# A change to a kernel

A Trainium2 kernel in raw Bass. Each change is traced through the code before it is run; then its result is given, and at the end why.

## The inputs

From the reference program:

~~~python
D_MODEL = 1024
BATCH = 1
SEQ = 512
DEPTH = 2
MLA_HEADS = 8
MLA_Q_LORA = 256
MLA_KV_LORA = 128
MLA_NOPE = 64
MLA_ROPE = 32
MLA_V = 64
MLA_WIDTH = MLA_HEADS * MLA_V
DIFF_HEADS = 4
DIFF_HEAD_DIM = 64
DIFF_WIDTH = DIFF_HEADS * 2 * DIFF_HEAD_DIM
DIFF_ROT = DIFF_HEAD_DIM // 4
ROPE_THETA = 500000.0
Q_BLOCK = 128
DEEPNORM_ALPHA = (2 * DEPTH) ** 0.25
DEEPNORM_BETA = (8 * DEPTH) ** -0.25
LN_EPS = 1e-5
RMS_EPS = 1e-6
IN_SPLITS = (MLA_Q_LORA, MLA_KV_LORA, MLA_ROPE, MLA_WIDTH,
             DIFF_WIDTH, DIFF_WIDTH, DIFF_WIDTH, DIFF_WIDTH, 2 * D_MODEL)
IN_COLS = sum(IN_SPLITS)
SSM_WIDTH = 512
SSM_GROUP = 16
SSM_GROUPS = SSM_WIDTH // SSM_GROUP
SSM_STATE = 64
LOG_DT_MIN = math.log(1e-3)
LOG_DT_MAX = math.log(1e-1)
ATTN_HEADS = 8
HEAD_DIM = 64
ATTN_WIDTH = ATTN_HEADS * HEAD_DIM
D_FF = 2816
FFN_RES = 0.5
N_SUB = 3
IN_WIDTH = SSM_WIDTH + 3 * ATTN_WIDTH + ATTN_HEADS + 2 * D_MODEL
_drawn_inputs = setup_inputs
def setup_inputs(seed=0):
    out = dict(first_inputs(seed))
    for name, value in second_inputs(seed + 1).items():
        if name != "x":
            out[name + "_2"] = value
    return out
def setup_inputs(seed=0):
    import zlib
    import numpy as np
    out = dict(_drawn_inputs(seed))
    spreads = {}
    factors = {'g_q': 8.0,
     'w_q_up': 3.417,
     'g_kv': 8.0,
     'w_kv_up': 3.075,
     'diff_lambda': 2.829,
     'g_diff': 8.0,
     'w_branch_a': 3.06,
     'b_merge': 8.0,
     'mod_b_2': 2.9,
     'norm_pre_2': 4.306,
     'norm_post_2': 5.621,
     'ssm_a_re_2': 200.0,
     'ssm_a_im_2': 65.64,
     'ssm_log_dt_2': 80.832,
     'ssm_b_re_2': 118.52,
     'ssm_b_im_2': 114.736,
     'ssm_c_re_2': 126.632,
     'ssm_c_im_2': 125.856}
    for name, (base, spread) in spreads.items():
        noise = np.random.default_rng([zlib.crc32(name.encode()), seed]).standard_normal(out[name].shape)
        drawn = base * np.exp(spread * noise) if base else spread * noise
        out[name] = __import__('jax').numpy.asarray(drawn.astype(out[name].dtype))
    for name, factor in factors.items():
        out[name] = (out[name] * factor).astype(out[name].dtype)
    return out
~~~

## The kernel

This version passes the check below. Parts that the changes do not touch are left out, as marked.

~~~python
import math
import numpy as np
import concourse.bass as bass
from concourse import mybir
from contextlib import ExitStack
F32 = mybir.dt.float32
F32R = mybir.dt.float32r
ALU = mybir.AluOpType
ACT = mybir.ActivationFunctionType
AX = mybir.AxisListType
P = 128
D = 1024
T = 512
DEPTH = 2
KT = D // P
TT = T // P
HA, QL, KVL, NOPE, ROPE, VH = 8, 256, 128, 64, 32, 64
# ... lines 18 to 23 left out
ALPHA = (2 * DEPTH) ** 0.25
LN_EPS, RMS_EPS, DIFF_EPS = 1e-5, 1e-6, 1e-5
C_KV = QL
C_KR = QL + KVL
C_GA = C_KR + ROPE
C_QD = C_GA + AW
C_KD = C_QD + DW
C_VD = C_KD + DW
C_GB = C_VD + DW
C_G = C_GB + DW
RING = 4
BLK = 1024
SW, SG, SN, SP_ = 512, 16, 16, 64
# ... lines 37 to 43 left out
NSUB = 3
MODC = NSUB * 3 * D
CH = 8
NC = T // CH
class Count:
    def __init__(self, sem):
        self.sem, self.n = sem, 0
    def mark(self, ins):
        ins.then_inc(self.sem, 1)
        self.n = self.n + 1
    def done(self, eng, ins):
        self.mark(ins)
        eng.wait_ge(self.sem, self.n)
def rotary_table(rot, places, offsets):
    half = rot // 2
# ... lines 59 to 79 left out
class Ring:
    def __init__(self, raw, hi, lo):
        self.raw, self.hi, self.lo = raw, hi, lo
    def signals(self, sem):
        own = Ring(self.raw, self.hi, self.lo)
        own.load = [sem(f"w_load{s}") for s in range(RING)]
        own.hi_done, own.lo_done, own.used = sem("w_hi_done"), sem("w_lo_done"), sem("w_used")
        return own
class Signals:
    def __init__(self, nc, ctx, ring, tag):
        self.nc, self.ctx, self.tag, self.sems = nc, ctx, tag, []
        self.ring = ring.signals(self.sem)
        self.evac = [self.sem(f"evacuated{b}") for b in range(8)]
        self.x_ready = self.sem("x_split")
    def sem(self, name):
        self.sems.append(self.ctx.enter_context(self.nc.semaphore(name + self.tag)))
        return self.sems[-1]
# ... lines 97 to 120 left out
def values(nc, pe, ring, b0, xh, xl, out, after=None):
# ... lines 122 to 142 left out
        last = nc.tensor.matmul(out[r, 0:P], weight, x[:, g * P:(g + 1) * P], start=start, stop=stop)
# ... lines 144 to 147 left out
        last = nc.tensor.matmul(out[:, g * P:(g + 1) * P], one_row, r, start=True, stop=True)
# ... lines 149 to 151 left out
        last = nc.tensor.matmul(out[:, t * P:(t + 1) * P], r[:, t:t + 1].broadcast_to([P, P]), ident, start=True, stop=True)
    return last
def first_block(nc, block, mem, consts, own, prev, after, bank, xT, xh, xl, l, w_in, g_q, w_q_up, g_kv, w_kv_up,
                diff_lambda, g_diff, w_branch_a, w_branch_b, b_merge, w_out, ln_gamma, ln_beta,
                lam_dram, c, mod_w, mod_cols, x_dram, tables, big):
    ident, rot_a, rot_d, rope_dram, ones, eps = consts
    ring, evac, s_x, sem = own.ring, own.evac, own.x_ready, own.sem
    V_GQ, V_GKV, V_GD, V_BM, V_LG, V_LB, V_C, NV = 0, 2, 3, 4, 20, 28, 36, 44
# ... lines 160 to 162 left out
    cs = mem("cs", [P, KT], F32)
# ... lines 164 to 175 left out
    VA = mem("VA", [P, TT, AW], F32)
    VD = mem("VD", [P, TT, DW], F32)
    QD = mem("QD", [P, HD, T], F32)
    KD = mem("KD", [P, HD, T], F32)
    SG = mem("SG", [P, 2 * TT, T], F32)
# ... lines 181 to 184 left out
    cnh = mem("cnh", [P, 3, T], F32R, over="SG")
    cnl = mem("cnl", [P, 3, T], F32R, over="SG", skip=4 * 3 * T)
    lat_r = mem("lat_r", [P, 8], F32, over="vrow")
    head_r = mem("head_r", [P, 4 * HD], F32, over="vrow", skip=32)
    newton = mem("newton", [P, 8], F32, over="vrow", skip=32 + 16 * HD)
# ... lines 190 to 194 left out
    YAl = mem("YAl", [P, 4, T], F32R, over="QT", skip=4 * 4 * T)
# ... lines 196 to 198 left out
    NG1 = KT // 2
    G1 = [mem(f"G1_{m}", [P, T], F32, over="KTr", skip=8 * T * m) for m in range(NG1)] + [PX[0], PX[2]] * 2
    G2 = [mem(f"G2_{m}", [P, T], F32, over="KTr", skip=8 * T * m + 4 * T) for m in range(NG1)] + [PX[1], PX[3]] * 2
    MH = [mem(f"MH{m}", [P, T], F32R, **(dict(over="KTr", skip=8 * T * m + 4 * T) if m < NG1 else
                                         dict(over="VD", skip=4 * T * (m - NG1)))) for m in range(KT)]
    ML = [mem(f"ML{m}", [P, T], F32R, **(dict(over="KTr", skip=8 * T * m) if m < NG1 else
                                         dict(over="PTr1", skip=4 * T * (m - NG1)))) for m in range(KT)]
    mraw = [mem(f"m_raw{i}", [P, 1024], F32, over=o, skip=4096 * k) for i, (o, k) in enumerate(
# ... lines 207 to 212 stand in the diff
    s_vec, s_vect, s_cols = sem("vectors_in"), sem("vectors_turned"), sem("vectors_ready")
    s_tab, s_set, s_xturn, s_xhi, s_high = (sem(x) for x in ("tables_in", "constants_set", "x_turned", "x_high", "next_high"))
    s_row = [sem(f"x_in{i}") for i in range(4)]
    s_sq, s_sums, s_std, s_cn = sem("squares"), sem("sums"), sem("std_ready"), sem("latent_split")
    s_rotated, s_rot, s_kr, s_krb = sem("swapped"), sem("rotary_ready"), sem("k_rope"), sem("k_rope_spread")
    s_th = sem("tanh_ready")
    s_sc, s_nm, s_p, s_tr, s_att = (sem(x) for x in ("scores", "negmax", "probs", "turned", "attended"))
    s_ya, s_yb, s_m, s_lsum = sem("y_a_split"), sem("y_b_split"), sem("merged_split"), sem("lambda_sum")
    s_lexp, s_stat = sem("lambda_exp"), sem("ln_stat")
    s_dev, s_lsq, s_sqd = sem("deviation"), sem("ln_square_taken"), sem("diff_square")
    s_norm, s_final = sem("normalised"), sem("ln_out")
    s_up, s_rope = sem("latent_up"), sem("rotary_tables")
# ... lines 225 to 230 stand in the diff
    B_BB = B_T + 3
    B_OUT = B_BB + NG1 + 1 + 4 * (KT - NG1 - 1)
    B_END = B_OUT + KT
    UPW = [QL // P * 384, QL // P * 384, 512, 512]
    def filler(n):
        if n < B_GB:
            return "ga", n - B_GA
        if n < B_F:
            return "gb", n - B_GB
        if n < B_T:
            return ("g1", "ba", "g2")[(n - B_F) % 3], (n - B_F) // 3
        if n < B_BB:
            return ("g1", "g2", "ba")[n - B_T], NG1
        if n <= B_BB + NG1:
            return "bb", n - B_BB
        if n < B_OUT:
            m, what = divmod(n - B_BB - NG1 - 1, 4)
            return ("g1", "g2", "ba", "bb")[what], NG1 + 1 + m
        return "out", n - B_OUT
    def width(n):
# ... lines 251 to 277 stand in the diff
        turn[label] = (b, used[b])
        used[b] += 1
    if prev is None:
        for i in range(KT):
# ... lines 282 to 304 left out
        hold(("r", 12 + s), 4 + s)
    for q in ("va", "vd", "ga"):
        for s in range(4):
# ... lines 308 to 313 stand in the diff
        hold(("t", j), 3 + j % 2)
        if j % (2 * TT) == 0:
            hold(("o", j // (2 * TT)), 5 + j // (2 * TT) % 2)
# ... lines 317 to 322 left out
    turns = {n: [g for g in range(NGR) if turned_after[g] == n] for n in range(B_VD, B_END)}
    order = []
    for j in range(ND):
        h, q = divmod(j - 8, TT)
        if j >= 8 and q == 0:
            order.append(("sumd", h))
        if j >= 8 and q == 1:
            order.append(("rootd", h))
        order.append(filler(B_GB + j))
        if j:
            order += [("mod", g) for g in turns[B_GB + j]]
    for i, label in enumerate(order):
        hold(label, 5 + 2 * (i % 2))
    order = [("sumd", 2), filler(B_T), ("rootd", 2), ("sumd", 3), filler(B_T + 1), ("rootd", 3)]
    order += [("mod", g) for g in turns[B_T]]
    for n in range(B_T + 2, B_OUT):
        order.append(filler(n))
        order += [("mod", g) for g in turns[n]]
# ... lines 341 to 344 left out
    for label, b in ((("mod", NGR - 5), 4), (("mod", NGR - 4), 5), (("out", 4), 6), (("mod", NGR - 3), 7), (("out", 5), 4),
                     (("mod", NGR - 2), 5), (("out", 6), 6), (("out", 7), 7), (("mod", NGR - 1), 4), ("near", 0), ("mean", 1), ("square", 2),
# ... lines 347 to 352 left out
    def free(pe, label):
# ... lines 354 to 356 left out
        elif prev is not None:
# ... lines 358 to 361 left out
    def read(ins, label):
        return ins.then_inc(evac[turn[label][0]], 1)
# ... lines 364 to 372 left out
    mw = mod_w[bass.ds(l, 1)].rearrange("a (k p) c -> p (a k) c", p=P)
    assert MODC == (KT + 1) * 1024
    @block.sync
    def _(sp):
        def source(n):
            if n < B_UP:
                first = ([0, P, 2 * P, C_KR - NOPE] + [C_QD + m * P for m in range(4)] + [C_KD + m * P for m in range(4)])[n]
                return w[:, :, first:first + P]
            if n < B_VD:
                b = n - B_UP
                return qup[:, :, b * 384:(b + 1) * 384] if b < 2 else kvup[:, :, (b - 2) * NOPE:(b - 1) * NOPE]
            if n < B_GA:
                b = n - B_VD
                return w[:, 2 * b:2 * b + 2, C_VD:C_VD + DW]
            kind, m = filler(n)
            ap, first = {"ga": (w, C_GA), "gb": (w, C_GB), "g1": (w, C_G), "g2": (w, C_G + D),
                         "ba": (wba, 0), "bb": (wbb, 0), "out": (wo, 0)}[kind]
            return ap[:, :, first + m * P:first + (m + 1) * P]
# ... lines 391 to 397 stand in the diff
            elif i < FIRST_CH:
                sp.wait_ge(ring.used, B_VD)
            elif slot < 7:
                sp.wait_ge(s_att, HA)
            else:
                sp.wait_ge(s_ya, 4)
            if slot in (3, 4) and i >= FIRST_CH:
# ... lines 405 to 410 stand in the diff
                part = slice(i * 256, i * 256 + 256)
                sp.dma_start(rows[:, :, part], x_dram.rearrange("(t p) d -> p t d", p=P)[:, :, part]).then_inc(s_row[i], 16)
        for n in range(B_END):
            if n < RING and prev is not None:
                sp.wait_ge(prev.ring.lo_done, prev.end + n - (RING - 1))
            if n == B_QD:
                if prev is not None:
                    sp.wait_ge(prev.s_spread, prev.spreads)
                for i, (ap, a) in enumerate(((g_q, V_GQ), (g_kv, V_GKV), (g_diff, V_GD), (b_merge, V_BM),
                                             (ln_gamma, V_LG), (ln_beta, V_LB), (c, V_C))):
                    k = ap.shape[1] // P
                    row = ap if ap is c else ap[bass.ds(l, 1)]
                    sp.dma_start(vrow[a:a + k, :], row.rearrange("a (k c) -> (a k) c", c=P)).then_inc(s_vec, 16)
                sp.dma_start(lp[0:1, :], diff_lambda[bass.ds(l, 1)].rearrange("a m d -> a (m d)")).then_inc(s_vec, 16)
                sp.dma_start(lamc[:, :], lam_dram[bass.ds(l, 1)].rearrange("a p c -> (a p) c")).then_inc(s_vec, 16)
            if n == 2 * RING:
# ... lines 427 to 432 stand in the diff
            fetch(sp, ring, n, n % 4, source(n))
        for i in range(NCH):
            if load_at[i] == B_END:
                modulation(i)
    @block.gpsimd
    def _(pool):
        if prev is None:
            for i, v in enumerate((1 / QL, 1 / P, 1 / D, 1.0)):
                nc.gpsimd.memset(ones[:, i, :], v).then_inc(s_set, 1)
            for i, v in enumerate((RMS_EPS, DIFF_EPS, LN_EPS)):
                nc.gpsimd.memset(eps[:, i:i + 1], v).then_inc(s_set, 1)
        for n in range(B_END):
            if n < RING and prev is not None:
# ... lines 446 to 448 left out
    def _(pe):
# ... lines 450 to 452 left out
        def product(out, n, s, kt, x, x_lo, wait=None, m=P):
            wh, wl = weights(n, s)
            for k in range(kt):
                if wait is not None:
# ... lines 457 to 460 left out
        if prev is None:
# ... lines 462 to 477 left out
                    last.then_inc(ring.used, 1)
        product(free(pe, ("lat", 3)), 3, 3, KT, xh, xl).then_inc(ring.used, 1)
        pe.wait_ge(s_vec, 16 * 9)
# ... lines 481 to 491 stand in the diff
            nc.tensor.matmul(out[rows, :], rot[rows, rows], src, start=True, stop=True).then_inc(s_rotated, 1)
        for s in range(4):
            n = B_QD + s
            product(free(pe, ("qd", s)), n, s, KT, xh, xl).then_inc(ring.used, 1)
            if s == 0:
                pe.wait_ge(s_sq, 3)
                b = free(pe, "sum_lat")
                token_sums(nc, b, (sq[:, 0, :], sq[:, 1, :]), ones[:, 0, 0:1])
                token_sums(nc, b[:, 4:8], (sq[:, 2, :],), ones[:, 1, 0:1]).then_inc(s_sums, 1)
# ... lines 501 to 545 left out
        def mod_turns(n):
            for g in turns[n]:
                mod_turn(g)
# ... lines 549 to 557 left out
        for n in range(B_GA, B_GB):
            fill(n)
            mod_turns(n)
# ... lines 561 to 574 left out
        def attend_a(i, keys):
# ... lines 576 to 582 left out
            for k in keys:
                for side in range(2):
                    h, r = 2 * p + side, slice(side * VH, side * VH + VH)
                    ins = nc.tensor.matmul(out[r, c], VA[:, k, h * VH:(h + 1) * VH], PTr[side][:, k, c],
                                           start=k == 0, stop=k == TT - 1)
                    if k == q == TT - 1:
# ... lines 589 to 596 stand in the diff
            turn_probs(("t", j), PX[j % 4])
            if j >= 2:
                attend_a(j // 2 - 1, (0, 1) if j % 2 == 0 else (2, 3))
        def scores_d(j):
# ... lines 601 to 607 left out
        def attend_d(h, k):
# ... lines 609 to 612 left out
            ins = nc.tensor.matmul(out[:, :], VD[:, k, h * P:(h + 1) * P], PTr[h % 2][:, k, :],
                                   start=k == 0, stop=k == TT - 1)
            if k == TT - 1:
                ins.then_inc(s_att, 1)
# ... lines 617 to 619 left out
        def sums_d(h):
            out = free(pe, ("sumd", h))
            pe.wait_ge(s_sqd, h + 1)
            token_sums(nc, out, (sqd[:, h, :],), ones[:, 1, 0:1]).then_inc(s_sums, 1)
# ... lines 624 to 627 left out
        for j in range(ND):
# ... lines 629 to 639 left out
            fill(B_GB + j)
            if j:
                mod_turns(B_GB + j)
# ... lines 643 to 645 left out
        fill(B_T)
        root_d(HD - 2)
        sums_d(HD - 1)
        fill(B_T + 1)
        root_d(HD - 1)
        mod_turns(B_T)
        for n in range(B_T + 2, B_OUT):
# ... lines 653 to 669 stand in the diff
                eng.wait_ge(s_dev, m + 1)
            else:
                wait_read(eng, ("out", m))
        def tile_sums(m):
            total, square = ((free(pe, x) if m == 0 else held(x)) for x in ("mean", "square"))
            deviated(pe, m)
            last = packed_sums(nc, total, xT[:, m, :], ones[:, 2, 0:32], m == 0, m == KT - 1)
# ... lines 677 to 679 left out
            packed_sums(nc, square, lnq[m % 4][:, :], ones[:, 2, 0:32], m == 0, m == KT - 1).then_inc(
                s_stat if m == KT - 1 else s_lsq, 1)
        for m in range(4, KT):
            n = B_OUT + m
            wh, wl = weights(n, n % 4)
            out = free(pe, ("out", m))
            for k in range(KT):
                if m == 4 and k == 2:
                    nc.tensor.matmul(free(pe, "near"), ones[:, 1, :], xT[:, 0, :], start=True, stop=True).then_inc(s_stat, 1)
                cc = slice(k * P, (k + 1) * P)
                last = mm3(nc, out, wh[:, cc], wl[:, cc], MH[k][:, :], ML[k][:, :], k == 0, k == KT - 1)
            last.then_inc(ring.used, 1)
            mod_turns(n)
# ... lines 693 to 699 left out
    def _(act):
# ... lines 701 to 723 left out
        nc.scalar.activation(cs[:, :], vcol[:, V_C:V_C + KT], ACT.Tanh, scale=0.5).then_inc(s_ctanh, 1)
# ... lines 725 to 748 left out
        act.wait_ge(ring.used, B_VD + 4)
# ... lines 750 to 752 left out
        for s in range(4):
            act.wait_ge(ring.used, B_GA + s + 1)
            nc.scalar.activation(SG[:, s, :], held(("ga", s))[:, :], ACT.Tanh, scale=0.5).then_inc(s_th, 1)
# ... lines 756 to 767 left out
        act.wait_ge(s_mused, FIRST_CH)
        act.wait_ge(s_mturn, FIRST_CH // 4)
# ... lines 770 to 788 left out
        def gate(n):
            kind, m = filler(n)
            act.wait_ge(ring.used, n + 1)
            if kind == "gb":
                nc.scalar.activation(SG[:, 4 + m, :], held((kind, m))[:, :], ACT.Tanh, scale=0.5).then_inc(s_th, 1)
            if kind in ("g1", "g2"):
                if m >= NG1:
                    act.wait_ge(s_tr, NA + ND)
                if m >= NG1 + 2:
                    act.wait_ge(s_m, m - 1)
                i = KT * (kind == "g2") + m
# ... lines 800 to 805 stand in the diff
                exp_d(j + 1)
            h, q = divmod(j, TT)
            if q == 0:
# ... lines 809 to 814 left out
            gate(B_GB + j)
        root_of(HD - 2)
        take_head(HD - 1)
        gate(B_T)
        root_of(HD - 1)
        for n in range(B_T + 1, B_OUT + 4):
            gate(n)
        nc.scalar.activation(lexp[:, 0:1], eps[:, 0:1], ACT.Sqrt)
        def hi_next(n):
            if after is not None:
# ... lines 825 to 837 left out
        for m in range(KT):
            act.wait_ge(s_norm, m + 1)
            nc.scalar.activation(xT[:, m, :], xT[:, m, :], ACT.Identity, bias=vcol[:, V_LB + m:V_LB + m + 1]).then_inc(s_final, 1)
            if after is not None:
# ... lines 842 to 846 left out
    def _(dve):
        step = Count(s_dve)
        V = nc.vector
# ... lines 850 to 862 left out
        V.tensor_reduce(lsum[:, :], lprod[:, :, :], AX.X, ALU.add).then_inc(s_lsum, 1)
        wait_read(dve, "vec")
        V.tensor_scalar(half_b[:, :], vcol[:, V_BM:V_BM + 16], 0.5, None, ALU.mult).then_inc(s_cols, 1)
        V.tensor_tensor(gdl[:, :], vcol[:, V_GD:V_GD + 1], lamc[:, 1:2], ALU.mult).then_inc(s_cols, 1)
        def small_root(n, x, label, e):
# ... lines 868 to 875 left out
            V.tensor_tensor(x, x, y, ALU.mult).then_inc(s_root, 1)
# ... lines 877 to 893 left out
        for i, label in enumerate(("root_q", "root_q", "root_kv")):
            wait_read(dve, ("lat", i))
            dve.wait_ge(s_spread, i // 2 + 1)
            ins = V.scalar_tensor_tensor(cT[:, i, :], cT[:, i, :], vcol[:, V_GQ + i:V_GQ + i + 1],
                                         held(label)[:, :], ALU.mult, ALU.mult)
            if i:
                read(ins, label)
                wait_read(dve, label)
            else:
                step.done(dve, ins)
# ... lines 904 to 911 left out
        def mod_columns(g):
            dve.wait_ge(s_mturn, g + 1)
            read(V.tensor_copy(mod_cols[:, bass.ds(l, 1), 4 * g:4 * g + 4], held(("mod", g))[:, None, 0:4]), ("mod", g))
        def chunk(i):
            g, slot = i // 4, slot_of[i]
            macc = (macc_a if i < FIRST_CH else macc_b)[g % 2]
            dve.wait_ge(s_mload[slot], 16 * uses[i] + 16)
            for k in range(2):
                w = mraw[slot][:, k * 512:(k + 1) * 512]
                cc = cs[:, 2 * (i % 4) + k:2 * (i % 4) + k + 1]
                if i % 4 == k == 0:
                    ins = V.tensor_scalar(macc[:, :], w, cc, None, ALU.mult)
                else:
                    ins = V.scalar_tensor_tensor(macc[:, :], w, cc, macc[:, :], ALU.mult, ALU.add)
                if k == 0:
# ... lines 927 to 940 stand in the diff
            read(V.scalar_tensor_tensor(SG[:, i, :], SG[:, i, :], 1.0, held(label)[:, :], ALU.add, ALU.mult), label)
        for n in range(B_VD, B_GB):
            chunks(n)
            if n >= B_GA:
                gated(n - B_GA)
# ... lines 946 to 948 left out
        def gate_pair(p):
            dve.wait_ge(s_att, 2 * p + 2)
            read(V.scalar_tensor_tensor(SG[:, p, :], held(("o", p))[:, :], 0.5, SG[:, p, :],
# ... lines 952 to 958 stand in the diff
                negmax_a(j + 2)
            wait_read(dve, ("s", j))
            step.done(dve, V.reciprocal(rinv[:, 0, j:j + 1], rsum[:, 0, j:j + 1]))
# ... lines 962 to 967 stand in the diff
                V.tensor_reduce(nmax[:, 1, 2 * j + m:2 * j + m + 1], held(("sd", j, m))[:, :], AX.X, ALU.max,
                                negate=True).then_inc(s_nm, 1)
        def probs_d(j):
# ... lines 971 to 974 left out
            step.done(dve, V.tensor_tensor(rinv[:, 1, 2 * j + 1:2 * j + 2], rinv[:, 1, 2 * j + 1:2 * j + 2], nlam[:, :], ALU.mult))
            step.done(dve, V.tensor_scalar(a[:, :], a[:, :], rinv[:, 1, 2 * j:2 * j + 1], None, ALU.mult))
            V.scalar_tensor_tensor(a[:, :], b[:, :], rinv[:, 1, 2 * j + 1:2 * j + 2], a[:, :], ALU.mult, ALU.add).then_inc(s_p, 1)
        def finish_head(h):
# ... lines 979 to 981 left out
            read(V.scalar_tensor_tensor(OD[:, h, :], OD[:, h, :], gdl[:, 0:1], held(label)[:, :], ALU.mult, ALU.mult), label)
            wait_read(dve, label)
            step.done(dve, V.tensor_tensor(OD[:, h, :], OD[:, h, :], SG[:, 4 + h, :], ALU.mult))
            split_dve(nc, dve, step, YBh[:, h, :], YBl[:, h, :], OD[:, h, :]).then_inc(s_yb, 1)
        def taken(n):
            kind, m = filler(n)
            if kind == "gb":
                gated(4 + m)
            if kind == "ba":
                dve.wait_ge(ring.used, n + 1)
                wait_read(dve, ("g1", m))
                label = (kind, m)
                read(V.scalar_tensor_tensor(G1[m][:, :], G1[m][:, :], 1.0, held(label)[:, :], ALU.add, ALU.mult), label)
                wait_read(dve, label)
            if kind == "bb":
                dve.wait_ge(ring.used, n + 1)
                wait_read(dve, ("g2", m))
                label = (kind, m)
                a, b = G1[m], G2[m]
                read(V.scalar_tensor_tensor(b[:, :], b[:, :], 1.0, held(label)[:, :], ALU.add, ALU.mult), label)
                wait_read(dve, label)
                step.done(dve, V.tensor_tensor(a[:, :], a[:, :], b[:, :], ALU.add))
                step.done(dve, V.tensor_scalar(MH[m][:, :], a[:, :], 0.5, None, ALU.mult))
                V.scalar_tensor_tensor(ML[m][:, :], a[:, :], 0.5, MH[m][:, :].bitcast(F32), ALU.mult, ALU.subtract).then_inc(s_m, 1)
                dve.wait_ge(s_m, m + 1)
# ... lines 1007 to 1010 left out
        for t in range(4):
            wait_read(dve, ("o", t))
            split_dve(nc, dve, step, YAh[:, t, :], YAl[:, t, :], SG[:, t, :]).then_inc(s_ya, 1)
# ... lines 1014 to 1019 stand in the diff
                negmax_d(j + 2)
            if h >= 2 and q == 0:
                small_root(h, head_r[:, 4 * (h - 2):4 * (h - 2) + 4], ("sumd", h - 2), DIFF_EPS)
            if h >= 2 and q == 1:
                finish_head(h - 2)
            chunks(B_GB + j)
            taken(B_GB + j)
        small_root(HD, head_r[:, 4 * (HD - 2):4 * (HD - 2) + 4], ("sumd", HD - 2), DIFF_EPS)
        chunks(B_T)
        small_root(HD + 1, head_r[:, 4 * (HD - 1):4 * (HD - 1) + 4], ("sumd", HD - 1), DIFF_EPS)
# ... lines 1030 to 1038 stand in the diff
            if m < 4:
                read(V.scalar_tensor_tensor(xT[:, m, :], xT[:, m, :], ALPHA, held(label)[:, :], ALU.mult, ALU.add), label)
            else:
                read(V.tensor_tensor(xT[:, m, :], xT[:, m, :], held(label)[:, :], ALU.add), label)
        for i in range(4 * (NGR - 4), NCH - 6):
            if i == 4 * (NGR - 3):
                mod_columns(NGR - 5)
            if i == 4 * (NGR - 2):
                mod_columns(NGR - 4)
# ... lines 1048 to 1050 left out
        def late_chunks(n):
            for i in range(NCH - 6, NCH):
                if chunk_at[i] == n:
                    if i == 4 * (NGR - 1):
                        mod_columns(NGR - 3)
                    chunk(i)
        late_chunks(B_OUT + 4)
# ... lines 1058 to 1062 left out
        for m in range(4, KT):
            ins = V.scalar_tensor_tensor(xT[:, m, :], xT[:, m, :], ALPHA, near, ALU.mult, ALU.subtract)
            if m < KT - 1:
                step.mark(ins)
            else:
                read(ins, "near")
        wait_read(dve, "near")
        dve.wait_ge(step.sem, step.n)
        for m in range(4, KT):
            residual(m)
            if m == 6:
                mod_columns(NGR - 2)
# ... lines 1075 to 1089 left out
        V.tensor_tensor(lstd[:, :], lstd[:, :], lnew[:, :], ALU.mult).then_inc(s_root, 1)
        dve.wait_ge(s_root, 2 + HD)
        V.scalar_tensor_tensor(lmean[:, :], lmean[:, :], -1.0, lstd[:, :], ALU.mult, ALU.mult).then_inc(s_root, 1)
        def normalise(m):
            x, g = xT[:, m, :], vcol[:, V_LG + m:V_LG + m + 1]
            ins = V.scalar_tensor_tensor(x, x, g, held("rstd")[:, :], ALU.mult, ALU.mult)
# ... lines 1096 to 1102 left out
            V.scalar_tensor_tensor(x, held("moved")[:, :], g, x, ALU.mult, ALU.add).then_inc(s_norm, 1)
# ... lines 1104 to 1124 left out
def second_block(nc, mem, consts, ring, bank, xT, xh, xl, l, mod_b, norm_pre,
                 norm_post, ffn_w_in, ffn_w_out, mix_w_in, forget_b, a_re, a_im, log_dt, b_re, b_im,
                 c_re, c_im, ssm_d, glu_w, attn_w_out, mix_w_out, mod_cols):
    ident, mask, ones, eps, u_dram, y_dram, g_dram = consts
    ctx = ExitStack()
    sems = []
    def sem(name):
        sems.append(ctx.enter_context(nc.semaphore(name)))
        return sems[-1]
    GP = NG // 2
# ... lines 1135 to 1147 left out
    macc = [mem(f"th{i}", [P, T], F32) for i in range(2)]
# ... lines 1149 to 1166 left out
    mem.at = big
    QT = mem("QT2", [P, HF // 2, T], F32)
    KTr = mem("KT2", [P, HF // 2, T], F32)
    VT = mem("VT", [P, TT, SW], F32)
# ... lines 1171 to 1180 left out
        return dict(over="vcol2", skip=64 * i) if i < 8 else dict(over="ones", skip=64 * i)
    small = {x: mem(x, [P, GP], mybir.dt.int32 if x == "ki" else F32, **home(x)) for x in places}
    small.update((x, mem(x, [P, GP], F32)) for x in ("rho", "u_r", "u_i", "v_r", "v_i"))
# ... lines 1184 to 1186 left out
    mem.at = big
    fwide = mem("fwide", [P, KT, P], F32, over="VT")
    fwh, fwl = mem("fwh", [P, KT, P], F32R, over="Kn"), mem("fwl", [P, KT, P], F32R, over="VT", skip=4 * KT * P)
    half = 4 * GP * NC
# ... lines 1191 to 1214 left out
    ring = ring.signals(sem)
    evac = [sem(f"evacuated{b}") for b in range(8)]
# ... lines 1217 to 1225 left out
    s = {x: sem(x) for x in names}
    used, turn = [0] * 8, {}
    def hold(label, b):
        turn[label] = (b, used[b])
        used[b] += 1
# ... lines 1231 to 1300 left out
    def read(ins, label):
        return ins.then_inc(evac[turn[label][0]], 1)
# ... lines 1303 to 1305 left out
    def taken(i, m):
        if i == 1:
            b, k = turn[("mo", m)]
            return evac[b], k + 1
        return evac[m % 2], turn[f"out{i // 2}"][m % 2] + m // 2 + 1
# ... lines 1311 to 1316 left out
    B_END = B_OF[1] + 32
# ... lines 1318 to 1331 left out
    def _(sp):
# ... lines 1333 to 1339 left out
        for a in range(4):
            own = ssm_d[bass.ds(l, 1)].rearrange("a (q j h m) -> a q j h m", q=2, j=CH, h=2)[:, a % 2, :, a // 2, :]
            sp.dma_start(dmat[32 * a:32 * a + SG, :, :], own.broadcast_to([SG, CH, SG])).then_inc(s["params_in"], 16)
# ... lines 1343 to 1392 left out
        for t in range(CH):
            sp.dma_start(U[t * SG:(t + 1) * SG, :, :], uv[:, t, :, :]).then_inc(s["u_in"], 16)
        def taps(first, end):
            for t in range(first, end):
                for a in range(4):
                    to = Mt[t * SG:(t + 1) * SG, :, 0:(CH - t) * SG].rearrange("p (q j h) c -> p q j h c", q=2, h=2)[:, a % 2, :, a // 2, :]
                    sp.dma_start(to, Kn[32 * a:32 * a + SG, :, t * SG:P]).then_inc(s["m_in"], 16)
# ... lines 1400 to 1417 left out
        for t in range(CH):
            sp.dma_start(yv[:, CH - 1 - t, :, :], Yc[t * SG:(t + 1) * SG, :, :]).then_inc(s["y_out"], 16)
# ... lines 1420 to 1459 left out
    def _(pe):
# ... lines 1461 to 1463 left out
        def product(out, n, b, kt, x, x_lo, wait=None, off=0, k0=0, total=None, at=0):
            wh, wl = weights(n, b)
            total = total or kt
            for k in range(kt):
                if wait is not None:
                    pe.wait_ge(wait, at + k0 + k + 1)
                cc = slice(off + k * P, off + k * P + P)
# ... lines 1471 to 1473 left out
        def products(labels, n0, x, x_lo, at, banks=None):
            banks = banks or [free(pe, label) for label in labels]
            for k in range(KT):
                pe.wait_ge(s["h_split"], at + k + 1)
                for b in range(4):
                    wh, wl = weights(n0 + b, b) if k == 0 else (ring.hi[b], ring.lo[b])
                    cc = slice(k * P, k * P + P)
# ... lines 1481 to 1501 left out
        def out_sums(i, m):
            for label, x in ([("ysq", ysq), ("ycr", ycr), ("sq", sqt)] if i < 2 else [("sq", sqt)]):
                out = free(pe, f"{label}{i}") if m == 0 else held(f"{label}{i}")
                if label == "sq":
                    pe.wait_ge(*taken(i, m))
# ... lines 1507 to 1510 left out
        def last_sums(i):
# ... lines 1512 to 1514 left out
            for label, x in ([("ysq", ysq), ("ycr", ycr), ("sq", sqt)] if i < 2 else [("sq", sqt)]):
                if label == "sq":
                    pe.wait_ge(*taken(i, KT - 1))
# ... lines 1518 to 1574 left out
        def gate(f, ks=range(KT)):
            out = free(pe, ("g", f)) if 0 in ks else held(("g", f))
            wh, wl = weights(B_G + f, f % 4)
            for k in ks:
                cc = slice(k * P, k * P + P)
# ... lines 1580 to 1660 left out
        def attend(g):
# ... lines 1662 to 1666 left out
            for k in range(q + 1):
                for side in range(2):
                    h, r = 2 * p + side, slice(side * 64, side * 64 + 64)
                    ins = nc.tensor.matmul(out[r, c], VT[:, k, h * 64:(h + 1) * 64], PTr[side][:, k, :],
                                           start=k == 0, stop=k == q)
                    if k == q == TT - 1:
                        ins.then_inc(s["attended"], 1)
# ... lines 1674 to 1702 left out
    def _(act):
        def hi(n, i=None, step=0):
# ... lines 1705 to 1709 left out
            else:
                per = step // 4
# ... lines 1712 to 1811 left out
        nc.scalar.activation(fl[0][:, :], fl[0][:, :], ACT.Ln, bias=ones[:, 3, 0:1]).then_inc(s["f_log"], 1)
# ... lines 1813 to 1819 left out
        def gate(f):
# ... lines 1821 to 1823 left out
            for i in range(2):
                before = [d for d in range(min(f, 12)) if buffer(d) is stg[i]]
                if f < 12 and buffer(f) is stg[i] and before:
                    act.wait_ge(s[f"gate_out{before[-1] % 2}"], 16 * (before[-1] // 2 + 1))
# ... lines 1828 to 1905 left out
    def _(dve):
        step = Count(s["dve_step"])
        V, S = nc.vector, small
        def tt(out, a, b, op):
            step.done(dve, V.tensor_tensor(out, a, b, op))
        def ts(out, a, x, op0, y=None, op1=None):
            ins = V.tensor_scalar(out, a, x, None, op0) if op1 is None else V.tensor_scalar(out, a, x, y, op0, op1)
# ... lines 1913 to 1928 left out
        V.tensor_tensor(flat[:, None, :], mod_cols[:, bass.ds(l, 1), :], vcol[:, None, 0:MODC // P], ADD).then_inc(s["modulation"], 1)
# ... lines 1930 to 1950 left out
        def entry_norm():
# ... lines 1952 to 1956 left out
            def scaled(k):
                ins = V.scalar_tensor_tensor(th[k % 2][:, :], xT[:, k, :], pre_s[:, 0, k:k + 1], held("pre0"), MUL, MUL)
                ins.then_inc(s["scaled"] if k < KT - 1 else evac[turn["pre0"][0]], 1)
# ... lines 1960 to 1970 left out
        def exit_norm(i):
# ... lines 1972 to 1988 left out
            def part(k):
                ins = V.tensor_tensor(y[:, k, :], y[:, k, :], held(label), MUL)
# ... lines 1991 to 1995 left out
            def added(k):
                if k == KT - 1:
                    wait_read(dve, label)
                else:
                    dve.wait_ge(step.sem, at[k])
                V.tensor_tensor(xT[:, k, :], xT[:, k, :], y[:, k, :], ADD).then_inc(s["y_sum"], 1)
            def scaled(k):
# ... lines 2003 to 2005 left out
                ins = V.scalar_tensor_tensor(th[k % 2][:, :], xT[:, k, :], pre_s[:, i + 1, k:k + 1], held(nxt), MUL, MUL)
                ins.then_inc(s["scaled"] if k < KT - 1 else evac[turn[nxt][0]], 1)
# ... lines 2008 to 2160 left out
        for i, label in enumerate(("crow_r", "crow_i")):
            dve.wait_ge(s["c_turned"], i + 1)
            for h in range(2):
                r = slice(h * SP_, (h + 1) * SP_)
                src = held(label)[r, :].rearrange("p (q h m) -> p q h m", h=2, m=SG)[:, :, h, :]
                ins = V.tensor_copy(ccol[r, i, :, :], src)
# ... lines 2167 to 2211 left out
        for a in range(4):
            own = Kn[32 * a:32 * a + SG, :, P - SG:P]
            V.tensor_tensor(own, own, dmat[32 * a:32 * a + SG, :, :], ADD).then_inc(s["skip_added"], 1)
# ... lines 2215 to 2309 left out
    first, last = min(x.num for x in sems), max(x.num for x in sems)
    assert last - first + 1 == len(sems)
    nc.sync.sem_clear(range(first, last + 1))
# ... lines 2313 to 2317 left out
    def __call__(self, name, shape, dtype, over=None, skip=0):
# ... lines 2319 to 2330 left out
def program(nc, out, arg):
    big_np, rope_np, lam_np = constants()
    rope_dram = nc.inline_tensor(rope_np, name="rotary")
# ... lines 2334 to 2336 left out
    with ctx:
        base = (nc.sbuf_base + 31) // 32 * 32
        size = (nc.sbuf_usable_end - base) // 32 * 32 - 64
        ctx.enter_context(nc.sbuf_tensor("arena", [P, size // 4], F32))
        mem = Memory(nc, base, base + size)
        bank = [ctx.enter_context(nc.psum_tensor(f"bank{b}", [P, T], F32))[:, :] for b in range(8)]
        tables = mem("tables_sb", [P, big_np.shape[1]], F32)
        ident, rot_a, rot_d, mask = (tables[:, i * P:(i + 1) * P] for i in range(4))
        ones = mem("ones", [P, 4, P], F32)
# ... lines 2346 to 2352 left out
        u_dram, y_dram = (nc.dram_tensor(x, (SW, T), F32, kind="Internal").ap() for x in ("u_scratch", "y_scratch"))
        g_dram = nc.dram_tensor("g_scratch", (12, P, T), F32, kind="Internal").ap()
# ... lines 2355 to 2388 left out
        mem.tag = ""
# ... lines 2390 to 2394 left out
        mem.at = start
# ... lines 2396 to 2421 left out
~~~

## The check

Each version is built for the chip and then run in the instruction-level simulator with its race detector on. The run must end, and the outputs must be finite and agree with the reference within bounds. A version can fail by a data race, a semaphore race, a deadlock, NaN or inf, wrong values, a read of memory that it has not written, or a refusal by the build. The simulator fills memory that was never written with NaN and refuses most reads of bytes that still belong to an earlier tile.

## Change 1, to the kernel above

~~~diff
--- before.py
+++ after.py
@@ -207,6 +207,8 @@
         [("PTr0", 0), ("PTr0", 1), ("PTr1", 0), ("SG", 2), ("SG", 3), ("VA", 0), ("VA", 1), ("SG", 0)])]
     macc_a = [mem(f"macc_a{i}", [P, T], F32, over="PTr1", skip=4096 + 4 * T * i) for i in range(2)]
     macc_b = [mem(f"macc_b{i}", [P, T], F32, over="SG", skip=4096 + 4 * T * i) for i in range(2)]
+    mhalf = [mem(f"m_half{i}", [P, T], F32, over="SG", skip=8192 + 4 * T * i) for i in range(3)]
+    macc_c = mem("macc_c", [P, T], F32, over="SG", skip=8192 + 4 * T * 3)
     lnq = [mem(f"lnq{i}", [P, T], F32, over="PTr0", skip=4 * T * i) for i in range(4)]
     lmean, lvar, lstd, lnew = (mem(x, [P, P], F32, over="PX1", skip=4 * P * i) for i, x in enumerate(("lmean", "lvar", "lstd", "lnew")))
     rows = mem("rows_in", [P, TT, D], F32, over="KTr")
@@ -225,6 +227,8 @@
     s_root, s_spread = sem("root_ready"), sem("root_spread")
     s_ctanh, s_mused, s_mturn = sem("c_tanh"), sem("mod_used"), sem("mod_turned")
     s_mload = [sem(f"mod_load{i}") for i in range(len(mraw))]
+    s_hload = [sem(f"half_load{i}") for i in range(3)]
+    s_hused = sem("half_used")
     s_dve, s_act = sem("dve_step"), sem("ln_square")
     B_QD, B_KD, B_UP, B_VD, B_GA, B_GB, B_F = 4, 8, 12, 16, 20, 24, 28
     B_T = B_F + 3 * NG1
@@ -251,27 +255,34 @@
         if B_UP <= n < B_UP + 4:
             return UPW[n - B_UP]
         return 4 * P if B_F <= n < B_OUT and filler(n)[0] in ("ba", "bb") else BLK
-    per = {B_VD: 2, B_VD + 1: 2, B_VD + 2: 2, B_VD + 3: 3, B_GA: 3, B_GA + 1: 3, B_GA + 2: 3, B_GA + 3: 2}
+    per = {B_VD: 2, B_VD + 1: 2, B_VD + 2: 2, B_VD + 3: 3, B_GA: 3, B_GA + 1: 2, B_GA + 2: 2}
     per.update((B_GB + j, 1) for j in range(16))
-    per.update({B_T: 1, B_T + 1: 1, B_T + 2: 1, B_BB + NG1: 1})
     for m, counts in enumerate(((2, 2, 1, 1), (2, 2, 1, 1), (1, 1, 1, 1))):
         per.update((B_BB + NG1 + 1 + 4 * m + i, x) for i, x in enumerate(counts))
     per.update({B_OUT: 2, B_OUT + 1: 2, B_OUT + 2: 3, B_OUT + 3: 3, B_OUT + 4: 2, B_OUT + 5: 2, B_OUT + 6: 2})
+    NCH, NGR = MODC // P, MODC // 512
+    FIRST_CH, HALF = 16, 8
+    SECOND_CH = FIRST_CH + HALF
     chunk_at = [n for n in sorted(per) for _ in range(per[n])]
-    NCH, NGR = MODC // P, MODC // 512
+    chunk_at[FIRST_CH:FIRST_CH] = [None] * HALF
     assert len(chunk_at) == NCH == 4 * NGR
-    FIRST_CH = 20
-    slot_of = [i % 5 for i in range(FIRST_CH)] + [5 + i % 3 for i in range(24)] + [3 + i % 5 for i in range(28)]
-    before = [max((d for d in range(i) if slot_of[d] == slot_of[i]), default=-1) for i in range(NCH)]
+    slot_of = [i % 5 for i in range(FIRST_CH)] + [None] * HALF + [5 + i % 3 for i in range(20)] + [3 + i % 5 for i in range(28)]
+    before = [max((d for d in range(i) if slot_of[d] is not None and slot_of[d] == slot_of[i]), default=-1) for i in range(NCH)]
     load_at, at = [], 0
     for i in range(NCH):
-        first = B_VD + 2 if before[i] < 0 and i < 3 else B_VD + 9 if before[i] < 0 and i < FIRST_CH else B_GB + 8
-        if before[i] < 0 and i > FIRST_CH + 3:
-            first = B_BB + 9
+        if slot_of[i] is None:
+            load_at.append(None)
+            continue
+        first = B_VD + 2 if i < 3 else B_VD + 9 if i < FIRST_CH else B_GB + 8
         at = max(at, first if before[i] < 0 else chunk_at[before[i]] + 9)
         load_at.append(min(at, B_END))
     uses = [sum(slot_of[d] == slot_of[i] for d in range(i)) for i in range(NCH)]
-    turned_after = [chunk_at[4 * g + 3] + 1 for g in range(NGR)]
+    def chunks_used(i):
+        return i + 1 if i < FIRST_CH else i + 1 - HALF
+    halves_at = {3 + h * 26 // 16: h for h in range(2 * HALF)}
+    half_turns = {17: 4, 30: 5}
+    half_columns = {20: 4}
+    turned_after = [None if chunk_at[4 * g + 3] is None else chunk_at[4 * g + 3] + 1 for g in range(NGR)]
     assert turned_after[NGR - 5:] == [B_OUT, B_OUT + 2, B_OUT + 4, B_OUT + 5, B_OUT + 7]
     used, turn = [0] * 8, {}
     def hold(label, b):
@@ -308,6 +319,8 @@
             hold((q, s), s)
     for g in range(FIRST_CH // 4):
         hold(("mod", g), 4 + g % 4)
+    for g in range(FIRST_CH // 4, SECOND_CH // 4):
+        hold(("mod", g), 7)
     NA, ND = HA * TT, HD * TT
     for j in range(NA):
         hold(("s", j), j % 3)
@@ -391,7 +404,7 @@
         def modulation(i):
             slot, first = slot_of[i], i // 4 * 512
             if before[i] >= 0:
-                sp.wait_ge(s_mused, before[i] + 1)
+                sp.wait_ge(s_mused, chunks_used(before[i]))
             elif i < 3:
                 sp.wait_ge(s_cn, 3)
                 sp.wait_ge(s_sums, 1)
@@ -405,6 +418,14 @@
                 sp.wait_ge(s_yb, HD)
             sp.dma_start(mraw[slot][:, :].rearrange("p (k c) -> p k c", k=2),
                          mw[:, 2 * (i % 4):2 * (i % 4) + 2, first:first + 512]).then_inc(s_mload[slot], 16)
+        def half(h):
+            i, k = FIRST_CH + h // 2, h % 2
+            if h < 3:
+                sp.wait_ge(s_mused, FIRST_CH - 1)
+            else:
+                sp.wait_ge(s_hused, h - 2)
+            sp.dma_start(mhalf[h % 3][:, None, :], mw[:, 2 * (i % 4) + k:2 * (i % 4) + k + 1,
+                                                     i // 4 * 512:i // 4 * 512 + 512]).then_inc(s_hload[h % 3], 16)
         if prev is None:
             sp.dma_start(tables[:, :], big[:, :]).then_inc(s_tab, 16)
             for i in range(4):
@@ -427,6 +448,9 @@
                 if prev is not None:
                     sp.wait_ge(prev.ring.used, prev.end)
                 sp.dma_start(rope_sb[:, :, :].rearrange("p a t -> p (a t)"), rope_dram[:, :]).then_inc(s_rope, 16)
+            if n == B_GB + 8:
+                for h in range(2 * HALF):
+                    half(h)
             for i in range(NCH):
                 if load_at[i] == n:
                     modulation(i)
@@ -481,11 +505,14 @@
         nc.tensor.transpose(free(pe, "vec")[:, 0:NV], vrow[0:NV, :], ident[0:NV, 0:NV]).then_inc(s_vect, 1)
         nc.tensor.matmul(free(pe, "lam")[:, 0:4 * DH], ones[0:1, 3, :], lp[0:1, :], start=True, stop=True).then_inc(s_vect, 1)
         def mod_turn(g):
-            macc = macc_a if g < FIRST_CH // 4 else macc_b
+            macc = macc_a[g % 2] if g < FIRST_CH // 4 else macc_c if g < SECOND_CH // 4 else macc_b[g % 2]
             out = free(pe, ("mod", g))
-            pe.wait_ge(s_mused, 4 * g + 4)
+            if FIRST_CH <= 4 * g < SECOND_CH:
+                pe.wait_ge(s_hused, 2 * (4 * g + 4 - FIRST_CH))
+            else:
+                pe.wait_ge(s_mused, chunks_used(4 * g + 3))
             for m in range(4):
-                last = nc.tensor.matmul(out[:, m:m + 1], macc[g % 2][:, m * P:(m + 1) * P], ones[:, 3, 0:1], start=True, stop=True)
+                last = nc.tensor.matmul(out[:, m:m + 1], macc[:, m * P:(m + 1) * P], ones[:, 3, 0:1], start=True, stop=True)
             last.then_inc(s_mturn, 1)
         def swap(i, src, rot, rows=slice(0, P)):
             out = free(pe, ("r", i))
@@ -589,8 +616,9 @@
                         ins.then_inc(s_att, 1)
         for j in range(3):
             scores_a(j)
-        mod_turns(B_GB)
         for j in range(NA):
+            if j in half_turns:
+                mod_turn(half_turns[j])
             if j + 3 < NA:
                 scores_a(j + 3)
             pe.wait_ge(s_p, j + 1)
@@ -653,17 +681,18 @@
             fill(n)
             mod_turns(n)
         banks = [free(pe, ("out", s)) for s in range(4)]
-        for k in range(KT):
-            pe.wait_ge(s_m, k + 1)
-            for s in range(4):
+        for k, s in [(k, s) for k in range(KT - 2) for s in range(4)] + [(k, s) for s in range(4) for k in (KT - 2, KT - 1)]:
+            if s == 0:
+                pe.wait_ge(s_m, k + 1)
+            for s in (s,):
                 wh, wl = weights(B_OUT + s, (B_OUT + s) % 4) if k == 0 else (ring.hi[(B_OUT + s) % 4], ring.lo[(B_OUT + s) % 4])
                 cc = slice(k * P, (k + 1) * P)
                 last = mm3(nc, banks[s], wh[:, cc], wl[:, cc], MH[k][:, :], ML[k][:, :], k == 0, k == KT - 1)
                 if k == KT - 1:
                     last.then_inc(ring.used, 1)
-            if k == 2:
+            if (k, s) == (2, 3):
                 mod_turn(NGR - 5)
-            if k == 5:
+            if (k, s) == (5, 3):
                 mod_turn(NGR - 4)
         def deviated(eng, m):
             if m < 4:
@@ -800,6 +829,8 @@
                 read(nc.scalar.activation((G2 if kind == "g2" else G1)[m][:, :], held((kind, m))[:, :], ACT.Tanh, scale=0.5,
                                           bias=half_b[:, i:i + 1]), (kind, m))
             hi(n + 4)
+        act.wait_ge(s_hused, 2 * HALF)
+        act.wait_ge(s_mturn, SECOND_CH // 4)
         exp_d(0)
         for j in range(ND):
             if j + 1 < ND:
@@ -927,14 +958,26 @@
                     step.done(dve, ins)
                 else:
                     ins.then_inc(s_mused, 1)
-                    dve.wait_ge(s_mused, i + 1)
+                    dve.wait_ge(s_mused, chunks_used(i))
         def chunks(n):
-            if n <= B_GA + 3 or B_GB + 1 < n < B_OUT:
+            if n <= B_GA + 3 or B_T < n < B_OUT:
                 for g in turns.get(n - 1, ()):
                     mod_columns(g)
             for i in range(NCH):
                 if chunk_at[i] == n:
                     chunk(i)
+        def half_chunk(h):
+            i, k = FIRST_CH + h // 2, h % 2
+            w, cc = mhalf[h % 3][:, :], cs[:, 2 * (i % 4) + k:2 * (i % 4) + k + 1]
+            dve.wait_ge(s_hload[h % 3], 16 * (h // 3) + 16)
+            if i % 4 == k == 0:
+                if i > FIRST_CH:
+                    dve.wait_ge(s_mturn, i // 4)
+                ins = V.tensor_scalar(macc_c[:, :], w, cc, None, ALU.mult)
+            else:
+                dve.wait_ge(s_hused, h)
+                ins = V.scalar_tensor_tensor(macc_c[:, :], w, cc, macc_c[:, :], ALU.mult, ALU.add)
+            ins.then_inc(s_hused, 1)
         def gated(i):
             label = ("ga", i) if i < 4 else ("gb", i - 4)
             dve.wait_ge(s_th, i + 1)
@@ -952,7 +995,6 @@
                                         ALU.mult, ALU.mult), ("o", p))
         negmax_a(0)
         negmax_a(1)
-        mod_columns(FIRST_CH // 4 - 2)
         mod_columns(FIRST_CH // 4 - 1)
         for j in range(NA):
             if j + 2 < NA:
@@ -962,6 +1004,11 @@
             V.tensor_scalar(PX[j % 4][:, :], PX[j % 4][:, :], rinv[:, 0, j:j + 1], None, ALU.mult).then_inc(s_p, 1)
             if j >= 2 * TT and j % (2 * TT) == TT - 1:
                 gate_pair(j // (2 * TT) - 1)
+            if j in halves_at:
+                half_chunk(halves_at[j])
+            if j in half_columns:
+                mod_columns(half_columns[j])
+        mod_columns(SECOND_CH // 4 - 1)
         def negmax_d(j):
             for m in range(2):
                 dve.wait_ge(s_sc, NA + 2 * j + m + 1)
@@ -1014,6 +1061,8 @@
         dve.wait_ge(s_ya, 4)
         for j in range(ND):
             h, q = divmod(j, TT)
+            for g in turns.get(B_GB + j - 1, ()):
+                mod_columns(g)
             if j + 1 < ND:
                 probs_d(j + 1)
             if j + 2 < ND:
@@ -1030,9 +1079,11 @@
         finish_head(HD - 2)
         finish_head(HD - 1)
         chunks(B_T + 1)
-        for n in range(B_T + 2, B_OUT):
+        for n in range(B_T + 2, B_OUT - 1):
             chunks(n)
             taken(n)
+        taken(B_OUT - 1)
+        chunks(B_OUT - 1)
         def residual(m):
             dve.wait_ge(ring.used, B_OUT + m + 1)
             label = ("out", m)
~~~

### Trace

1. Hunks in order.
 - Memory: `mhalf[0..2]` at SG bytes 8192, 10240 and 12288, and `macc_c` at 14336.
 - Semaphores: `s_hload[3]` and `s_hused`.
 - Schedule: new `per`, `FIRST_CH` 20 to 16, `None` entries for chunks 16..23, new `slot_of`, `load_at`, `chunks_used`, `halves_at` and `half_turns`.
 - Holds: `("mod", 4)` and `("mod", 5)` on bank 7.
 - SP: `modulation` counts through `chunks_used`; `half(h)` issues 16 loads at `B_GB + 8`.
 - PE: `mod_turn` picks `macc_c`; `mod_turns(B_GB)` is dropped, and turns 4 and 5 come at j 17 and 30; the `out` loop is reordered.
 - ACT: two waits before `exp_d(0)`.
 - DVE: new `chunks` condition, `half_chunk`, one explicit `mod_columns` removed, `mod_columns` for halves, a column loop at the top of the D loop, and the last `taken` before `chunks`.

2. Counts. MODC is 9216, so NCH = 72 and NGR = 18. B_GB = 24, B_T = 40, B_BB = 43, B_OUT = 60. `per` gives 16 chunks at n 16..22, 16 at 24..39, 16 at 48..59 and 16 at 60..66. With 8 None this is 72, so the length assertion holds. Chunks 14 and 15 sit at n = 22, so `turned_after[3]` = 23. Groups 6 to 9 give 28, 32, 36, 40. Groups 13 to 17 give 60, 62, 64, 65, 67, matching the second assertion.

3. SG space. SG is 8 × 2048 = 16384 bytes, and `macc_c` ends exactly there. Do the halves overlay live buffers? Slots 3 and 4 of `mraw` are SG 8192 and 12288. Among the first 16 chunks, chunk 14 is the last user of slot 4 and chunk 13 of slot 3. `sp.wait_ge(s_mused, FIRST_CH - 1)` waits for 15, that is chunks 0..14. DVE itself waited on `s_mused` in `chunk` before it writes `macc_c`. That overlay is ordered. On the other side, `gb` tanh writes SG[:, 4:8] only after `act.wait_ge(s_hused, 16)` and `s_mturn` 6, so PE has read `macc_c` by then.

4. Half loads. h = 3 waits `s_hused` >= 1, which means half 0 is consumed and buffer 0 is free. h = 15 waits 13, so half 12, the same buffer 0, is consumed. `s_hload[0]` wants 16, 32, ..., 96 for h = 0, 3, ..., 15. Each load into a buffer is issued only after its previous load was consumed, so no two DMAs in flight share a semaphore. The operand [P,1,512] matches the source.

5. Could the halves deadlock? Halves fall at j = 3, 4, 6, ..., 27; h = 7 at 14 and h = 8 at 16. h = 8 waits `s_mturn` >= 5, from PE's turn 4 at the top of j = 17. PE in j = 16 wants `s_p` 17, which DVE increments in its j = 16 before `half_chunk`. PE therefore moves on to j = 17, where `s_hused` >= 8 already holds. Turn 5 at j = 30 wants 16, reached at j = 27. `mod_columns(4)` at j = 20 frees bank 7 for turn 5. SP stays in the half list at n = 32 while earlier weights are already issued. No cycle appears.

6. Each group's columns should be taken once. Groups 0..2 have turns at 18, 20, 21 and are taken by `chunks(19)`, `chunks(21)`, `chunks(22)`. Group 3 is taken by the explicit `mod_columns(FIRST_CH // 4 - 1)` = `mod_columns(3)` before the A loop. Group 4 is taken at j = 20, group 5 after the A loop. Now the D loop: `for g in turns.get(B_GB + j - 1, ())`. At j = 0 the key is 23, and `turns[23]` is [3], since `turns` covers `range(B_VD, B_END)`. So `mod_columns(3)` runs a second time. The old `chunks` condition `B_GB + 1 < n` skipped exactly this key.

7. What does the second call do? `dve.wait_ge(s_mturn, 4)` is long met. `("mod", 3)` is on bank 4 + 3 = 7. That bank now holds group 5's sums, or a later label, so columns 12..15 of `mod_cols` receive other values. The second block adds `mod_cols` into its modulation, so finite wrong values would follow. `read` also adds one increment to `evac[7]` that no hold counted.

8. Follow `evac[7]`. The D order places labels on banks 5 and 7 in turn: gb0 on 5, gb1 on 7, gb2 on 5, gb3 on 7, then at j = 4 g1_0 on 5 and ("mod", 6) on 7. By `hold`, PE's wait before mod 6 must require the read of gb3; the body of `free` is left out, but `used[b]` is the count it has. With one surplus increment that wait is met once gb1 is read.

9. Does anything else order PE's mod 6 write after gb3's read? DVE in j = 3 does `probs_d(4)`, then `chunks(27)`, then `taken(27)`, whose `gated(7)` reads bank 7. PE's mod 6 waits `s_mused` for chunk 27 (`chunks_used(27)` = 20), which comes before that read. The `s_p` of `probs_d(4)` comes before it too. `gated` may also wait on ACT's `s_th`, which makes it later. Nothing printed orders the PE write after the DVE read, in one bank and the same partitions. The Trainium skill's PSUM page says two engines on one bank and quadrant at once collide, with no arbitration.

10. A second case is at j = 8: sumd 0 on bank 7, ba_1 on 5, mod 7 on 7. PE's mod 7 should wait for DVE's read of sumd 0 in `small_root(2, ...)`. The surplus lets it pass; its `s_mused` wait is for chunk 31 in DVE's j = 7. That is unordered as well, and `root_d` comes only a step later.

11. Is it rather a semaphore race? The bank 7 increments up to gb3 come from DVE in program order, so the wait has a definite increment. What is missing is the order of the accesses.

12. Remaining places. The `out` loop still takes each `s_m` value at s = 0 before its k: for k = 6 and 7, s = 0 comes first, so later s are covered. Turns 13 and 14 stay at (2,3) and (5,3). The final `taken(59)` before `chunks(59)` changes DVE order only; turn 13 waits for chunk 55 on PE after k = 2, whose `s_m` values come earlier. No cycle.

13. Weighing. The duplicated `mod_columns(3)` is certain. It corrupts four modulation columns, seen only at the output comparison, and skews `evac[7]`, leaving PE writes to bank 7 unordered with DVE reads from j = 4 of the D loop. The race detector should meet that first; wrong values are the next likely report.

Verdict before the run: it fails with a data race (chance of passing: 4 in 100).

### Result

The version failed with a data race.

~~~text
PsumBankConflict: PSUM bank conflict (core 0): PE WRITE(bank7) and the earlier Activation READ(bank7) both use PSUM bank 7, partitions 0-31, and nothing orders them: the earlier instruction is Activation instruction #168 and engine PE is only synchronized with Activation instructions through #167.
Prior Instruction I-3766 : ACT Activation wait:S[w_used_l0]>=28 out=[dt.float32@SG_l0_89_set+3584:[[4096, 128], [1, 512]]] in=[dt.float32@bank7_set:[[512, 128], [1, 512]], 0, 0.5, 0] func=ActivationFunctionType.Tanh  update:S[tanh_ready_l0]++1
Current Instruction I-2171 :  PE Matmult wait:S[mod_used_l0]>=20 out=[dt.float32@bank7_set:[[512, 128], [1, 1]]] in=[dt.float32@ones_50_set+384:[[512, 128], [1, 1]], dt.float32@macc_b0_l0_142_set:[[512, 128], [1, 128]]] start_tensor_calc=True stop_tensor_calc=True tile_size=(128, 128) tile_position=(0, 0) 
~~~

## Trying a fix

Steps 6 to 9 found this fault. The PE write is `("mod", 6)`: `macc_b0`, `mod_used` 20. The Activation read, #168, is the tanh of gb3 into SG offset 3584 = 7 · 512, earlier than the `gated(7)` read that step 9 weighs.

~~~diff
--- before.py
+++ after.py
@@ -1062,5 +1062,5 @@
         for j in range(ND):
             h, q = divmod(j, TT)
-            for g in turns.get(B_GB + j - 1, ()):
+            for g in turns[B_GB + j - 1] if j else ():
                 mod_columns(g)
             if j + 1 < ND:
~~~

Skipping j = 0 leaves group 3 to its explicit call; keys 24 to 38 still give groups 6, 7 and 8, and `chunks(B_T + 1)` takes group 9. `evac[7]` then matches the holds, so mod 6 waits for `gated(7)`, which follows the tanh through `s_th`. No space or semaphore is added. The recount finds no circular wait in the column takes; the risk left is a fault in the half loads or the reordered `out` loop that this one hid. Chance of passing: 86 in 100.

The patched version passed the check.

The run confirms that no conflict is left in the check; the patched version was not run on a chip. The patch cures the fault: group 3 keeps its one explicit take, so the surplus increment is gone. It gives up nothing of the change. The printed lines show no other doubled take. The pass covers the half loads and the reordered `out` loop together, and no run tested either alone.

## Why change 1 failed

The deciding rule is in the message: two engines use one PSUM bank and the same partitions, and nothing orders them; the Trainium skill's PSUM page gives the reason: two engines on one bank and quadrant at once raise an error, and colliding reads mostly return wrong data. Before the change, the `chunks` condition `B_GB + 1 < n` kept key 23 out, so each `read` on bank 7 had its own `hold`. On the chip such a run could report that error or return wrong data. By the code, the second copy also puts wrong sums in four columns; that outcome was not run.

The trace in hindsight. Step 6 decided it, and steps 7 to 9 carried it to `evac[7]` and PE's write for mod 6. Step 6 is wrong in one word: the old condition skipped not "exactly this key" but keys 23 and 24, since it was false for n = 24 and n = 25.

Step 9 is loose on the reader: "`gated` may also wait on ACT's `s_th`". The printed body begins `dve.wait_ge(s_th, i + 1)`, and ACT's Tanh reads the same bank first. That ACT read is what the message names, while the trace named only DVE's.

Step 8 rested on the left-out body of `free`, and so does the statement in the try that mod 6 waits for `gated(7)`; both results fit that count. By the code, the patched version has neither the wrong columns of step 7 nor the sumd 0 case of step 10, since both came from the same second call.

To carry over. When a loop that retires per-step work is moved or its condition rewritten, evaluate its key at the first trip and check that each group is read exactly once. A second `read` also shifts every later wait on that bank's counter.
